# A change to a kernel

A Trainium2 kernel in raw Bass. Each change is traced through the code before it is run; then its result is given, and at the end why.

## The inputs

From the reference program:

~~~python
D_MODEL = 1024
BATCH = 1
SEQ = 512
DEPTH = 1
D_POOL = D_MODEL // 2
POOL_WINDOWS = (2, 4, 8, 16)
POOL_GROUP = D_POOL // len(POOL_WINDOWS)
D_GLA_V = D_MODEL // 2
GLA_HEADS = 4
GLA_DK = (D_GLA_V // 2) // GLA_HEADS
GLA_DV = D_GLA_V // GLA_HEADS
GLA_RANK = 16
GATE_NORM = 16.0
GLA_CHUNK = 64
D_IN = D_POOL + 2 * GLA_HEADS * GLA_DK + 2 * D_GLA_V + 2 * GLA_RANK
N_EXPERTS = 32
N_GROUPS = 4
EXPERTS_PER_GROUP = N_EXPERTS // N_GROUPS
TOP_K = 2
D_FF = 512
MOE_BLOCK = 512
EPS = 1e-6
kernel_name = "hybrid_pool_gla_groupmoe_adaln_encoder"
_drawn_inputs = setup_inputs
def setup_inputs(seed: int = 0) -> dict:
    key = jax.random.key(seed)
    ks = jax.random.split(key, 20)
    f32 = jnp.float32
    nrm = lambda k, shape, scale: jax.random.normal(k, shape, f32) * scale
    L, D = DEPTH, D_MODEL
    return {
        "x": nrm(ks[0], (BATCH, SEQ, D), 1.0),
        "c": nrm(ks[1], (BATCH, D), 1.0),
        "w_mod": nrm(ks[2], (L, D, 6 * D), 0.5 * D ** -0.5),
        "b_mod": nrm(ks[3], (L, 6 * D), 0.02),
        "w_in": nrm(ks[4], (L, D, D_IN), D ** -0.5),
        "w_pool": nrm(ks[5], (L, len(POOL_WINDOWS), POOL_GROUP, POOL_GROUP), POOL_GROUP ** -0.5),
        "pool_scale": 1.0 + nrm(ks[6], (L, D_POOL), 0.02),
        "w_gk_up": nrm(ks[7], (L, 2, GLA_RANK, GLA_HEADS * GLA_DK), GLA_RANK ** -0.5),
        "b_gk": nrm(ks[8], (L, 2, GLA_HEADS * GLA_DK), 0.1),
        "gla_norm_g": 1.0 + nrm(ks[9], (L, GLA_DV), 0.02),
        "w_out": nrm(ks[10], (L, D, D), D ** -0.5),
        "w_router": nrm(ks[11], (D, N_EXPERTS), D ** -0.5),
        "b_router": nrm(ks[12], (N_EXPERTS,), 0.01),
        "w1": nrm(ks[13], (L, N_EXPERTS, D, D_FF), D ** -0.5),
        "w3": nrm(ks[14], (L, N_EXPERTS, D, D_FF), D ** -0.5),
        "w2": nrm(ks[15], (L, N_EXPERTS, D_FF, D), D_FF ** -0.5),
        "final_g": 1.0 + nrm(ks[16], (D,), 0.02),
    }
def setup_inputs(seed=0):
    import zlib
    import numpy as np
    out = dict(_drawn_inputs(seed))
    spreads = {}
    factors = {'pool_scale': 5.452, 'b_gk': 4.255, 'gla_norm_g': 4.331, 'final_g': 2.869}
    for name, (base, spread) in spreads.items():
        noise = np.random.default_rng([zlib.crc32(name.encode()), seed]).standard_normal(out[name].shape)
        drawn = base * np.exp(spread * noise) if base else spread * noise
        out[name] = __import__('jax').numpy.asarray(drawn.astype(out[name].dtype))
    for name, factor in factors.items():
        out[name] = (out[name] * factor).astype(out[name].dtype)
    return out
~~~

## The kernel

This version passes the check below. Parts that the changes do not touch are left out, as marked.

~~~python
from contextlib import ExitStack
import numpy as np
import concourse.bass as bass
# ... lines 4 to 9 stand in the diff
AX_X = mybir.AxisListType.X
P = 128
D = 1024
S = 512
KD = D // P
NT = S // P
DG = 512
WINDOWS = (2, 4, 8, 16)
HEADS, DK, DV = 4, 64, 128
# ... lines 19 to 22 left out
E_N, G_N, EPG = 32, 4, 8
# ... lines 24 to 29 left out
UNIT = 4096
SLOTS = 8
# ... lines 32 to 37 left out
EXTRA_AHEAD = EXTRA_STEPS - EXTRA_UP + 1
A_AHEAD = Y_AHEAD = 2
SC = dict(c=(0, 8), bmod=(8, 24), pscale=(24, 28), bgk=(28, 32), ng=(32, 33), eps=(33, 34))
# ... lines 41 to 48 stand in the diff
    out, at, ed = [], 0, 0
    for w in WINDOWS:
        out.append((at, w // 2, ed))
        at += S + w - 1
# ... lines 53 to 55 left out
def constants():
    r = np.arange(P)
    cp = np.zeros((P, CP_N), np.float32)
    cp[:, 0:128] = np.eye(P)
    cp[:, 128:192] = np.arange(CAP)[None]
    cp[:, 192:200] = -CAP * np.arange(ROUNDS)[None]
    ct = np.zeros((P, CT_N), np.float32)
    ct[:, 0:512] = (np.arange(S) % CHUNK != 0)[None]
# ... lines 64 to 69 stand in the diff
    cm[:, 128:256] = same & (r[:, None] > r[None, :])
    ce = np.zeros((P, EDGE_N), np.float32)
    t = np.arange(S)
    for w, (_, _, ed) in zip(WINDOWS, POOL_AT):
        cnt = np.minimum(t - w // 2 + w - 1, S - 1) - np.maximum(t - w // 2, 0) + 1
# ... lines 75 to 79 left out
JOBS = ([f"mr{i}" for i in range(4)] + ["mcol"] + [f"xT{k}" for k in range(KD)]
        + [f"u{i}" for i in range(4)] + ["r", "q0", "q1", "k0", "k1"] + [f"gk{i}" for i in range(4)]
        + [f"v{i}" for i in range(4)] + [f"yp{i}" for i in range(4)] + [f"g{i}" for i in range(4)]
        + [f"m{a}{i + j}" for i in (4, 6) for a in "rb" for j in range(2)]
        + [f"att{d}{h}" for d in range(2) for h in range(HEADS)]
        + [f"kdt{d}{p}" for d in range(2) for p in range(2)]
# ... lines 86 to 94 stand in the diff
SU = {n: i for i, n in enumerate(STREAM)}
PRE_UNITS = len(STREAM)
SPLIT = ["u", "qk", "v", "g", "wo0", "wo1"]
DEPTH = 4
LAST_JOB = ["u3", "k1", "v3", "g3", "wo03", "wo13"]
OUT_SCALAR = ([f"mr{i}" for i in range(4)] + [f"xT{k}" for k in range(KD)]
              + [f"u{i}" for i in range(4)] + ["r", "q0", "q1", "k0", "k1"] + [f"gk{i}" for i in range(4)]
# ... lines 102 to 113 stand in the diff
def build(nc, A, out, g2_row, x1_row):
    ctx = ExitStack()
    with ctx:
        def sb(name, shape, dt=F32):
            return ctx.enter_context(nc.sbuf_tensor(name, shape, dt))
        def sem(name):
            return ctx.enter_context(nc.semaphore(name))
        first = (nc.sbuf_base + 63) // 64 * 64
        total = SLOTS * UNIT + 4 * UNIT + 3 * D + 960
        def place(name, at, shape, dt=F32):
# ... lines 124 to 130 stand in the diff
        YA = SLOTS * UNIT + 4 * UNIT
        ring = place("ring", 0, [P, SLOTS, UNIT])
        x1 = place("x1", X1, [P, NT, D])
        mid = place("mid", MID, [P, UNIT])
        low = place("low", LOW, [P, UNIT])
# ... lines 136 to 139 left out
        cat_hi = [place("pool_hi", MID + 2048, [P, 4, S], F32R), place("gla_hi", BIG, [P, 4, S], F32R)]
        cat_lo = [place("pool_lo", 5 * UNIT, [P, 4, S], F32R), place("gla_lo", 6 * UNIT, [P, 4, S], F32R)]
# ... lines 142 to 147 left out
        spread = place("spread", YA, [P, 3 * D])
# ... lines 149 to 152 left out
        extra_rows = place("extra_rows", YA, [P, D])
        y_lo = place("y_lo", YA + D, [P, D], F32R)
        slot_tok = place("slot_tok", YA + 2 * D, [P, 2, S], F32R)
        onehot_t = place("onehot", LOW, [P, NT, P], F32R)
        after = place("after", 4 * UNIT, [P, 2 * UNIT])
# ... lines 158 to 163 stand in the diff
            assert at[0] <= 960
            return keep[:, at[0] - n:at[0]]
        cp = take(CP_N)
        ident, iota, offs = cp[:, 0:128], cp[:, 128:192], cp[:, 192:200]
        cols = take(SC_N)
        col = {n: cols[:, a:b] for n, (a, b) in SC.items()}
        wrt = take(KD * E_N).rearrange("p (k e) -> p k e", k=KD)
# ... lines 171 to 176 left out
        count_i = take(PAIRS).bitcast(I32)
        modc = take(16)
        cs = take(KD)
        ssq = take(NT)
        rstd = take(NT)
# ... lines 182 to 188 stand in the diff
        v_s = scr[:, 2048:4096].rearrange("p (t c) -> p t c", t=NT)
        g_s = scr[:, 4096:6144].rearrange("p (h t) -> p h t", h=HEADS)
        up = scr[:, 4096:4096 + POOL_N]
# ... lines 192 to 202 stand in the diff
        rt_s, rt_sel, rt_a, rt_tmp = (rt[:, i * 128:(i + 1) * 128].rearrange("p (t e) -> p t e", t=NT) for i in range(4))
        rt_srt = rt[:, 512:640].rearrange("p (t g e) -> p t g e", t=NT, g=G_N)
        rt_gs, rt_goh = (rt[:, 640 + i * 16:656 + i * 16].rearrange("p (t g) -> p t g", t=NT) for i in range(2))
        rt_in, rt_oh1, rt_oh2 = (scr[:, 1024 + i * 32:1056 + i * 32].rearrange("p (t e) -> p t e", t=NT) for i in range(3))
# ... lines 207 to 210 left out
        acc = mid[:, :].rearrange("p (t n) -> p t n", t=NT)
# ... lines 212 to 219 left out
        cat = low[:, :].rearrange("p (k t) -> p k t", k=KD)
# ... lines 221 to 225 left out
        h2t = low[:, :].rearrange("p (k t) -> p k t", k=KD)
# ... lines 227 to 234 left out
        bank = [ctx.enter_context(nc.psum_tensor(f"bank{i}", [P, 512], F32)) for i in range(8)]
        def sems(names):
            return [sem(n) for n in names.split()]
        landed = [sem(f"landed{i}") for i in range(SLOTS)]
        x_in = [sem(f"x_in{t}") for t in range(NT)]
        cols_in, ident_in, keep_in, tmp_in, small_in, wr_in, bias_in = sems(
            "cols_in ident_in keep_in tmp_in small_in wr_in bias_in")
        job_done, out_scalar, out_vector = sems("job_done out_scalar out_vector")
        vector_chain, pool_chain = sems("vector_chain pool_chain")
        cs_ready, cb_ready, ssq_ready, std_ready, xn_ready = sems("cs_ready cb_ready ssq_ready std_ready xn_ready")
        h_parts, wr_parts, w_hi_ready, w_lo_ready, chunk_used = sems("h_parts wr_parts w_hi_ready w_lo_ready chunk_used")
        cat_hi_ready, cat_lo_ready, h2_hi_ready, h2_lo_ready, x1_saved = sems(
# ... lines 247 to 254 stand in the diff
        a_done, sil_ready, hid_ready, t_done, hidt_ready = sems(
# ... lines 256 to 261 stand in the diff
        w_mod, w_in, w_out = A["w_mod"][0], A["w_in"][0], A["w_out"][0]
        def rows(w):
            return w.rearrange("(k p) n -> p k n", p=P)
# ... lines 265 to 278 left out
        tail_x = ring[:, s0, :].rearrange("p (t n) -> p t n", t=NT)
        tail_g2, tail_fg = ring[:, s0 + 1, 0:D], ring[:, s0 + 1, D:2 * D]
# ... lines 281 to 294 left out
        def used_up(eng, n):
# ... lines 296 to 300 left out
            else:
                eng.wait_ge(job_done, JOB["mr" + name[1:]] + 1)
        @block.sync
        def _(sp):
# ... lines 305 to 320 left out
            for n in range(SLOTS):
                if n < PRE_SLOTS:
                    used_up(sp, [m for m in range(PRE_UNITS) if m % PRE_SLOTS == n][-1])
                elif n == PRE_SLOTS:
                    sp.wait_ge(job_done, JOB["wo13"] + 1)
                    sp.wait_ge(g2_saved, 16)
                elif n == 6:
                    sp.wait_ge(routed, 1)
                    sp.wait_ge(job_done, len(JOBS))
                    sp.wait_ge(out_vector, len(OUT_VECTOR))
# ... lines 331 to 355 left out
            sp.dma_start(tail_g2, g2_row.to_broadcast([P, D])).then_inc(tail_in, 16)
            sp.dma_start(tail_x, x1_row.rearrange("(t p) n -> p t n", p=P)).then_inc(tail_in, 16)
            sp.dma_start(tail_fg, A["final_g"].rearrange("(a n) -> a n", a=1).to_broadcast([P, D])).then_inc(tail_in, 16)
            out_r = out[0].rearrange("(t p) n -> p t n", p=P)
            for t in range(NT):
                sp.wait_ge(fin, t + 1)
                sp.dma_start(out_r[:, t, :], acc[:, t, :]).then_inc(stored, 16)
            sp.wait_ge(stored, 16 * NT)
        def full(eng, name):
            eng.wait_ge(job_done, JOB[name] + 1)
            return bank[JOB[name] % 8]
        def read_out(eng, name):
            if name in OUT_SCALAR:
                eng.wait_ge(out_scalar, OUT_SCALAR.index(name) + 1)
            else:
                eng.wait_ge(out_vector, OUT_VECTOR.index(name) + 1)
        @block.tensor
        def _(pe):
            mm = nc.tensor.matmul
            todo = iter(JOBS)
            def start(name):
                assert next(todo) == name, name
                j = JOB[name]
                if j >= 8:
                    read_out(pe, JOBS[j - 8])
                return bank[j % 8]
# ... lines 382 to 385 left out
            def mod_rows(i):
                b = start(f"mr{i}")
                w = slot_in(f"m{i}")
                for k in range(KD):
                    j = k % 4
                    last = mm(b[32 * j:32 * j + 32, :], cb[:, k, :], w[:, k, :], start=k < 4, stop=k >= 4,
                              tile_position=(0, 32 * j), skip_group_check=True)
                last.then_inc(job_done, 1)
# ... lines 394 to 401 left out
            last.then_inc(job_done, 1)
            for k in range(KD):
# ... lines 404 to 409 left out
                last.then_inc(job_done, 1)
# ... lines 411 to 415 left out
            def low_rank():
# ... lines 417 to 420 left out
                last.then_inc(job_done, 1)
            def product(unit_name, names, a_hi, a_lo, stationary_w, ready=None):
                banks = [start(n) for n in names]
                for k in range(KD):
                    c = KD * SPLIT.index(unit_name) + k
                    pe.wait_ge(w_hi_ready, c + 1)
                    pe.wait_ge(w_lo_ready, c + 1)
                    if ready is not None:
                        ready(k)
                    for i, b in enumerate(banks):
                        s_ = slice(i * P, (i + 1) * P)
                        if stationary_w:
                            last = three(b[:, :], a_hi[:, k, :], a_lo[:, k, :], w_hi[:, c % DEPTH, s_], w_lo[:, c % DEPTH, s_],
                                         k, k == KD - 1, True)
                        else:
                            ah, al = (a_hi[:, k], a_lo[:, k]) if unit_name[0] != "w" else (a_hi[k // 4][:, k % 4], a_lo[k // 4][:, k % 4])
                            last = three(b[:, :], ah[:, s_], al[:, s_], w_hi[:, c % DEPTH, :], w_lo[:, c % DEPTH, :],
                                         k, k == KD - 1, False)
                        if k == KD - 1:
                            last.then_inc(job_done, 1)
                    if k < KD - 1:
                        last.then_inc(chunk_used, 1)
# ... lines 443 to 466 left out
            for d in range(2):
                for pr in range(2):
                    b = [start(f"att{d}{2 * pr + hh}") for hh in range(2)]
                    pe.wait_ge(qe_ready, 2 * d + pr + 1)
                    for t in range(NT):
                        c = slice(t * P, (t + 1) * P)
                        for hh in range(2):
                            r = slice(hh * DK, (hh + 1) * DK)
                            last = mm(b[hh][:, c], ke[r, d, pr, c], qe[r, d, pr, c], start=True, stop=True)
                            if t == NT - 1:
                                last.then_inc(job_done, 1)
            for d in range(2):
                for pr in range(2):
# ... lines 480 to 484 left out
                    last.then_inc(job_done, 1)
            mod_pair(8)
            read_out(pe, "v3")
            for d in range(2):
                for pr in range(2):
                    read_out(pe, f"kdt{d}{pr}")
                    b = [start(f"upd{d}{pr}{par}") for par in range(2)]
                    for t in range(NT):
                        for hh in range(2):
                            for par in range(2):
# ... lines 495 to 499 left out
                                if t == NT - 1 and hh == 1:
                                    last.then_inc(job_done, 1)
            mod_pair(10)
            for pr in range(2):
# ... lines 504 to 506 left out
                for t in range(NT):
# ... lines 508 to 517 left out
                    for n, (d, ch, si) in enumerate(parts):
                        c = slice(ch * CHUNK, (ch + 1) * CHUNK)
                        for hh in range(2):
                            r = slice(hh * DK, (hh + 1) * DK)
# ... lines 522 to 555 stand in the diff
                    pe.wait_ge(h2_ready, t + 1)
                    for j in range(4):
                        k = 4 * hf + j
                        last = nc.tensor.transpose(b[:, j * P:(j + 1) * P], h2[:, t, k * P:(k + 1) * P], ident)
# ... lines 560 to 577 stand in the diff
            A1, A3, TB, Y0, Y1, G0, G1, CA = bank
            SUM_BANKS = (TB, CA, Y0, Y1)
            extra_n = pe.alloc_register("pe_extra_rounds")
# ... lines 581 to 729 left out
        def _(act):
# ... lines 731 to 750 left out
            def high_parts(c0, c1):
                for c in range(c0, c1):
                    n = SU[SPLIT[c // KD]]
                    if SPLIT[c // KD][0] == "w":
                        act.wait_ge(scaled, c - 4 * KD + 1)
                    elif c % KD == 0 or c == c0:
                        act.wait_ge(landed[n % PRE_SLOTS], 16 * (n // PRE_SLOTS + 1))
                    part_free(act, c)
                    nc.scalar.copy(w_hi[:, c % DEPTH, :], raw_chunk(c)).then_inc(w_hi_ready, 1)
            read_out(act, "mcol")
            for k in range(KD):
# ... lines 762 to 764 left out
                a(h_tmp[:, k % 2, :], b[:, :], ACT.Identity, bias=modc[:, k:k + 1], scale=modc[:, 8 + k:9 + k]).then_inc(out_scalar, 1)
# ... lines 766 to 769 left out
            for g in range(4):
                b = full(act, f"u{g}")
                o, left, _ = POOL_AT[g]
                nc.scalar.copy(up[:, o + left:o + left + S], b[:, :]).then_inc(out_scalar, 1)
            b = full(act, "r")
            nc.scalar.copy(r_t, b[0:2 * RANK, :]).then_inc(out_scalar, 1)
            high_parts(12, 20)
            for i, name in enumerate(("q0", "q1", "k0", "k1")):
                b = full(act, name)
                dst = (q_s, q_s, k_s, k_s)[i][:, i % 2, :]
                a(dst, b[:, :], ACT.Copy, scale=DK ** -0.5 if i < 2 else 1.0).then_inc(out_scalar, 1)
            for i in range(4):
                b = full(act, f"gk{i}")
                a(la[:, i // 2, i % 2, :], b[:, :], ACT.Identity, bias=col["bgk"][:, i:i + 1]).then_inc(out_scalar, 1)
# ... lines 784 to 788 left out
            for i in range(4):
                act.wait_ge(gate_exp, i + 1)
                a(bb[:, i // 2, i % 2, :], bb[:, i // 2, i % 2, :], ACT.Ln, bias=1.0).then_inc(softplus, 1)
            high_parts(24, 28)
            for g in range(4):
                b = full(act, f"yp{g}")
                a(cat[:, g, :], b[:, :], ACT.Copy, scale=col["pscale"][:, g:g + 1]).then_inc(out_scalar, 1)
            high_parts(28, 32)
            for h in range(HEADS):
                b = full(act, f"g{h}")
                a(g_s[:, h, :], b[:, :], ACT.Silu).then_inc(out_scalar, 1)
            act.wait_ge(b_ready, 4)
            def decays(i):
                d, pr = i // 2, i % 2
                a(qe[:, d, pr, :], bb[:, d, pr, :], ACT.Exp, scale=1.0 / GATE_NORM).then_inc(exp_ready, 1)
                a(ke[:, d, pr, :], bb[:, d, pr, :], ACT.Exp, scale=-1.0 / GATE_NORM).then_inc(exp_ready, 1)
                whole = bb[:, d, pr, :].rearrange("p (c n) -> p c n", n=CHUNK)[:, :, (CHUNK - 1) if d == 0 else 0]
                a(decay[:, i, :], whole, ACT.Exp, scale=1.0 / GATE_NORM).then_inc(exp_ready, 1)
            def mod_part(i):
                b = full(act, f"mr{i}")
                if i >= 6:
                    act.wait_ge(job_done, JOB[f"mb{i - 2}"] + 1)
# ... lines 811 to 818 stand in the diff
                    act.wait_ge(kd_ready, 4)
                nc.scalar.copy(kdtok[:, i // 2, i % 2, :, :].rearrange("p t c -> p (t c)"), b[:, :]).then_inc(out_scalar, 1)
            for i in range(8, 12):
                mod_part(i)
            def high_cat(k):
                nc.scalar.copy(cat_hi[k // 4][:, k % 4, :], cat[:, k, :]).then_inc(cat_hi_ready, 1)
            read_out(act, "yp3")
            act.wait_ge(job_done, JOB["upd111"] + 1)
            for k in range(4):
                high_cat(k)
            act.wait_ge(job_done, JOB["mb11"] + 1)
            act.wait_ge(g2_saved, 16)
# ... lines 831 to 856 stand in the diff
            A1, A3, TB, Y0, Y1, G0, G1, CA = bank
            extra_n = act.alloc_register("act_extra_rounds")
# ... lines 859 to 868 left out
            def gathered(q, buf, first=False):
# ... lines 870 to 873 left out
                nc.scalar.copy(slot_tok[:, buf, :], CA[:, :]).then_inc(pt_ready, 1)
                if not first:
                    act.wait_ge(yl_ready, 2 * q)
                nc.scalar.copy(w_slot[:, buf:buf + 1], A1[:, 0:1]).then_inc(w_ready, 1)
# ... lines 878 to 888 left out
            def pair(it, j, last_pair=False):
# ... lines 890 to 893 left out
                def extra_round(r):
# ... lines 895 to 900 left out
                    nc.scalar.copy(w_slot[:, nb:nb + 1], A1[:, 0:1]).then_inc(extra, 1)
# ... lines 902 to 907 left out
                    nc.scalar.copy(hid_t.rearrange("p k s -> p (k s)"), TB[:, :]).then_inc(extra, 1)
# ... lines 909 to 916 left out
                if last_pair:
                    act.wait_ge(c_done, 8 * p + 8)
                    for hf in range(2):
                        c = slice(hf * 512, (hf + 1) * 512)
                        act.wait_ge(end_ready, hf + 1)
                        nc.scalar.copy(y_hi[:, c], y_end[:, c]).then_inc(yh_ready, 1)
# ... lines 923 to 934 left out
            for t in range(NT):
                act.wait_ge(acc_done, 8 * PAIRS + 2 * t + 2)
                a(x1[:, t, :], acc[:, t, :], ACT.Square, accum_out=ssq[:, t:t + 1]).then_inc(fin_ssq, 1)
                act.wait_ge(fin_ssq, t + 1)
                a(rstd[:, t:t + 1], ssq[:, t:t + 1], ACT.Sqrt, bias=col["eps"], scale=1.0 / D).then_inc(fin_std, 1)
        @block.vector
        def _(dve):
            v = nc.vector
            n_chain = [0]
            def link(ins):
                n_chain[0] += 1
                ins.then_inc(vector_chain, 1)
                dve.wait_ge(vector_chain, n_chain[0])
            dve.wait_ge(cs_ready, 1)
            v.tensor_copy(cb, cs.unsqueeze(2).to_broadcast([P, KD, 32])).then_inc(cb_ready, 1)
            dve.wait_ge(std_ready, 1)
            link(v.reciprocal(rstd, rstd))
            for t in range(NT):
                v.tensor_scalar(xn[:, t, :], x1[:, t, :], rstd[:, t:t + 1], None, ALU.mult).then_inc(xn_ready, 1)
            b = full(dve, "mcol")
            link(v.tensor_tensor(modc, b[:, 0:16], col["bmod"], ALU.add))
            v.tensor_scalar(modc[:, 8:16], modc[:, 8:16], 1.0, None, ALU.add).then_inc(out_vector, 1)
            def low_weights(c0, c1):
                for c in range(c0, c1):
                    dve.wait_ge(w_hi_ready, c + 1)
                    v.tensor_tensor(w_lo[:, c % DEPTH, :], raw_chunk(c), w_hi[:, c % DEPTH, :].bitcast(F32),
                                    ALU.subtract).then_inc(w_lo_ready, 1)
# ... lines 962 to 972 left out
            low_weights(6, 20)
            for i in range(4):
                read_out(dve, f"gk{i}")
                y, t = la[:, i // 2, i % 2, :], bb[:, i // 2, i % 2, :]
# ... lines 977 to 982 stand in the diff
                link(v.scalar_tensor_tensor(y, y, 0.0, t, ALU.min, ALU.subtract))
                if i // 2 == 0:
                    ins = v.tensor_tensor_scan(t, reset, y, 0.0, ALU.mult, ALU.add)
                else:
                    ins = v.tensor_tensor_scan(t[:, ::-1], reset, y[:, ::-1], 0.0, ALU.mult, ALU.add)
                ins.then_inc(b_ready, 1)
            low_weights(24, 28)
            for t in range(NT):
                b = full(dve, f"v{t}")
                v.tensor_copy(v_s[:, t, :], b[:, :]).then_inc(out_vector, 1)
            low_weights(28, 32)
            read_out(dve, "k1")
            def decayed(i):
                d, pr = i // 2, i % 2
                dve.wait_ge(exp_ready, 3 * i + 3)
                v.tensor_tensor(qe[:, d, pr, :], qe[:, d, pr, :], q_s[:, pr, :], ALU.mult)
                v.tensor_tensor(ke[:, d, pr, :], ke[:, d, pr, :], k_s[:, pr, :], ALU.mult).then_inc(qe_ready, 1)
                dve.wait_ge(qe_ready, i + 1)
                v.tensor_tensor(kd[:, d, pr, :].rearrange("p (c n) -> p c n", n=CHUNK),
                                ke[:, d, pr, :].rearrange("p (c n) -> p c n", n=CHUNK),
                                decay[:, i, :].unsqueeze(2).to_broadcast([P, NCH, CHUNK]), ALU.mult).then_inc(kd_ready, 1)
            def mod_row(i):
                b = full(dve, f"mb{i}")
                c = slice((i % 2) * 512, (i % 2 + 1) * 512)
                bias = bias_b[:, (i - 4) * 512:(i - 3) * 512]
                if i < 10:
                    v.scalar_tensor_tensor((g1b, sh2b, sc2b)[(i - 4) // 2][:, c], b[:, :], 1.0 if i in (8, 9) else 0.0, bias,
# ... lines 1010 to 1022 stand in the diff
                for h in range(HEADS):
                    b = full(dve, f"att{d}{h}")
                    if d:
                        read_out(dve, f"att0{h}")
                    m = masks[:, d * P:(d + 1) * P].bitcast(I32).unsqueeze(1).to_broadcast([P, NT, P])
                    v.copy_predicated(att[:, h, :].rearrange("p (t i) -> p t i", t=NT), m,
                                      b[:, :].rearrange("p (t i) -> p t i", t=NT)).then_inc(out_vector, 1)
            mod_row(8)
            mod_row(9)
            for d in range(2):
                for pr in range(2):
# ... lines 1034 to 1039 left out
                    for i, n in enumerate(order):
# ... lines 1041 to 1043 left out
                        else:
                            s_in = st[d][:, pr, n - 1 if d == 0 else n, :]
                            ins = v.scalar_tensor_tensor(s_out, s_in, decay[:, 2 * d + pr, n:n + 1], upd(n), ALU.mult, ALU.add)
                        if i < NCH - 2:
                            link(ins)
                        else:
                            ins.then_inc(out_vector, 2)
            mod_row(10)
            mod_row(11)
            def low_cat(k):
                dve.wait_ge(cat_hi_ready, k + 1)
                v.tensor_tensor(cat_lo[k // 4][:, k % 4, :], cat[:, k, :], cat_hi[k // 4][:, k % 4, :].bitcast(F32),
                                ALU.subtract).then_inc(cat_lo_ready, 1)
            read_out(dve, "mb11")
# ... lines 1058 to 1075 stand in the diff
                return v.tensor_tensor(x1[:, t, c], x1[:, t, c], b[:, :], ALU.add).then_inc(out_vector, 1)
            for t in range(NT):
                residual(0, t)
            low_weights(44, 48)
            for t in range(NT):
                residual(1, t)
            for t in range(NT):
# ... lines 1083 to 1085 left out
                v.tensor_tensor(h2[:, t, :], h2[:, t, :], sh2b, ALU.add).then_inc(h2_ready, 1)
            dve.wait_ge(keep_in, 48)
            read_out(dve, "lg")
            gview = lambda z: z.rearrange("p t (g e) -> p t g e", g=G_N)
            big4 = [P, NT, G_N, EPG]
# ... lines 1091 to 1107 left out
            goh4 = rt_goh.unsqueeze(3).to_broadcast(big4)
            link(v.tensor_tensor(gview(rt_tmp), gview(rt_sel), goh4, ALU.mult))
            link(v.tensor_reduce(rt_in, gview(rt_tmp).rearrange("p t g e -> p t e g"), AX_X, ALU.add))
            link(v.tensor_tensor(rt_srt, rt_srt, goh4, ALU.mult))
            link(v.tensor_reduce(rt_t12, rt_srt[:, :, :, 0:2].rearrange("p t g e -> p t e g"), AX_X, ALU.add))
# ... lines 1113 to 1120 stand in the diff
            link(v.tensor_tensor(gwt[:, :, 0:E_N], gwt[:, :, 0:E_N], rt_m.unsqueeze(2).to_broadcast([P, NT, E_N]), ALU.mult))
            b = full(dve, "rk")
            v.scalar_tensor_tensor(rankm[:, :, 0:E_N], b[:, 0:NT * E_N].rearrange("p (t e) -> p t e", t=NT), 1.0, rt_a,
                                   ALU.add, ALU.mult).then_inc(out_vector, 1)
# ... lines 1125 to 1129 left out
            v.tensor_reduce(count_f, b[:, 0:E_N].rearrange("p (a e) -> p a e", e=2), AX_X, ALU.max).then_inc(out_vector, 1)
            read_out(dve, "cnt")
            v.tensor_copy(count_i, count_f).then_inc(routed, 1)
# ... lines 1133 to 1137 left out
            def one_hot(q, off, cols_ready, cols_count):
                v.tensor_scalar(rank_pair, rankm[:, :, bass.ds(2 * q, 2)], off, None, ALU.add).then_inc(cols_ready, 1)
# ... lines 1140 to 1156 left out
            for s_, n_ in ((a_done, A_AHEAD), (y_done, Y_AHEAD), (hid_ready, 1), (hidt_ready, 1), (pt_ready, 1),
                           (yh_ready, 2), (yl_ready, 2), (extra, EXTRA_AHEAD)):
                dve.sem_inc(s_, n_)
            dve.wait_ge(routed, 1)
            dve.wait_ge(job_done, len(JOBS))
            dve.wait_ge(out_scalar, len(OUT_SCALAR))
            dve.sem_inc(moe_init, 1)
            one_hot(0, 0.0, rank_cols, 1).then_inc(p_ready, 1)
            dve.wait_ge(moe_init, 3)
# ... lines 1166 to 1176 stand in the diff
                    dve.wait_ge(y_done, 2 * p + 1 + hf + Y_AHEAD)
                    v.scalar_tensor_tensor(y_end[:, c], (Y0, Y1)[hf][:, :], w_slot[:, j % 2:j % 2 + 1], tail_g2[:, c],
                                           ALU.mult, ALU.mult).then_inc(end_ready, 1)
                for hf in range(2):
# ... lines 1181 to 1186 stand in the diff
                    dve.wait_ge(pt_psum, p + 1)
                    one_hot(p + 1, 0.0, rank_cols, p + 2).then_inc(p_ready, 1)
                add_up(p, range(4))
                dve.wait_ge(a_done, 2 * p + 2 + A_AHEAD)
                dve.wait_ge(sil_ready, p + 1)
                v.tensor_tensor(hid, sil, A3[:, :], ALU.mult).then_inc(hid_ready, 1)
                add_up(p, range(4, 8))
                def extra_round(r):
# ... lines 1195 to 1202 left out
                    v.tensor_tensor(hid_x, sil, A3[:, :], ALU.mult).then_inc(extra, 1)
# ... lines 1204 to 1210 left out
                    if last_pair:
                        ins.then_inc(extra, 1)
                        dve.sem_inc(extra_vector, 1)
# ... lines 1214 to 1225 left out
                for j in range(PPI):
                    pair(it, j)
            for j in range(PPI):
# ... lines 1229 to 1234 stand in the diff
                dve.wait_ge(fin_std, t + 1)
                v.reciprocal(rstd[:, t:t + 1], rstd[:, t:t + 1]).then_inc(fin_rec, 1)
                dve.wait_ge(fin_rec, t + 1)
                v.scalar_tensor_tensor(acc[:, t, :], acc[:, t, :], rstd[:, t:t + 1], tail_fg,
                                       ALU.mult, ALU.mult).then_inc(fin, 1)
        @block.gpsimd
        def _(pool):
            g_ = nc.gpsimd
            n_chain = [0]
            def link(ins):
                n_chain[0] += 1
                ins.then_inc(pool_chain, 1)
                pool.wait_ge(pool_chain, n_chain[0])
            pool.wait_ge(job_done, JOB["mcol"] + 1)
            g_.memset(up, 0.0).then_inc(pads_zero, 1)
            pool.wait_ge(tmp_in, 16)
            for g, w in enumerate(WINDOWS):
# ... lines 1252 to 1266 left out
                g_.tensor_tensor(u, src[:, 0:S], u, ALU.subtract).then_inc(pooled, 1)
                pool.wait_ge(pooled, g + 1)
            pool.wait_ge(job_done, JOB["g3"] + 1)
            pool.dma_start(bias_b, A["b_mod"][:, 2 * D:6 * D].to_broadcast([P, 4 * D])).then_inc(bias_in, 16)
            pool.wait_ge(qe_ready, 4)
            g_.memset(scr[:, 0:2048], 0.0).then_inc(att_zero, 1)
            def with_g1(c0, c1):
                for c in range(c0, c1):
# ... lines 1275 to 1279 left out
                    g_.tensor_tensor(w, w, g1b[:, hf * 512:(hf + 1) * 512], ALU.mult).then_inc(scaled, 1)
# ... lines 1281 to 1287 left out
            pool.wait_ge(h2_ready, NT)
# ... lines 1289 to 1292 left out
            for t in range(NT):
                pool.wait_ge(h2_hi_ready, t + 1)
                g_.tensor_tensor(h2_lo[:, t, :], h2[:, t, :], h2_hi[:, t, :].bitcast(F32), ALU.subtract).then_inc(h2_lo_ready, 1)
# ... lines 1296 to 1301 stand in the diff
    from concourse import mybir as _mybir
    from concourse.bass_utils import run_bass_kernel_spmd as _run
    f32 = _np.float32
    z = {k: _np.asarray(v) for k, v in inputs.items()}
    cp, ct, cm, i32 = constants()
# ... lines 1307 to 1332 left out
~~~

## The check

Each version is built for the chip and then run in the instruction-level simulator with its race detector on. The run must end, and the outputs must be finite and agree with the reference within bounds. A version can fail by a data race, a semaphore race, a deadlock, NaN or inf, wrong values, a read of memory that it has not written, or a refusal by the build. The simulator fills memory that was never written with NaN and refuses most reads of bytes that still belong to an earlier tile. The race detector takes semaphore waits and drains, with what follows from them, as order. Queue order serves between TensorE's matmuls and transposes, except in the row-tile case below; on another engine it does not order a compute instruction's write after an earlier compute instruction's read, whatever the distance. It also counts as data races, when nothing orders them, two engines on one PSUM bank and 32-partition quadrant, reads included; two matmuls from different row tiles of one tiling mode into one bank and quadrant; and two Pool instructions in which different Q7 cores both read or both write the same 16 partitions, the cores being counted from each operand's start partition. A wait on an engine's compute instruction covers its earlier compute instructions. Most reads of SBUF or PSUM bytes last written under another tensor's name are refused, padding included.

## Change 1, to the kernel above

~~~diff
--- before.py
+++ after.py
@@ -4,6 +4,7 @@
 from concourse import mybir
 F32 = mybir.dt.float32
 F32R = mybir.dt.float32r
+BF16 = mybir.dt.bfloat16
 I32 = mybir.dt.int32
 ALU = mybir.AluOpType
 ACT = mybir.ActivationFunctionType
@@ -41,8 +42,8 @@
 SC_N = 34
 CP = dict(ident=(0, 128), iota=(128, 192), off=(192, 200))
 CP_N = 200
-CT = dict(reset=(0, 512), ones=(512, 640), sel=(640, 768), lower=(768, 896))
-CT_N = 896
+CT = dict(reset=(0, 512), ones=(512, 640), sel=(640, 768), lower=(768, 896), fold=(896, 928))
+CT_N = 928
 CM_N = 256
 CE_N = 2 * 26
 def pool_offsets():
@@ -64,6 +65,7 @@
     ct[:, 512:640] = 1.0
     ct[0::32, 640:768] = 1.0
     ct[:, 768:896] = r[:, None] < r[None, :]
+    ct[:, 896:928] = r[:, None] % E_N == np.arange(E_N)[None]
     cm = np.zeros((P, CM_N), np.float32)
     same = r[:, None] // CHUNK == r[None, :] // CHUNK
     cm[:, 0:128] = same & (r[:, None] <= r[None, :])
@@ -86,9 +88,9 @@
         + [f"m{a}{8 + j}" for a in "rb" for j in range(2)]
         + [f"upd{d}{p}{par}" for d in range(2) for p in range(2) for par in range(2)]
         + [f"m{a}{10 + j}" for a in "rb" for j in range(2)]
-        + [f"o{h}" for h in range(HEADS)] + ["ss"] + [f"rb{h}" for h in range(HEADS)]
+        + [f"o{h}" for h in range(HEADS)] + [f"rb{h}" for h in range(HEADS)]
         + [f"wo{hf}{t}" for hf in range(2) for t in range(NT)]
-        + [f"hT{t}{hf}" for t in range(NT) for hf in range(2)] + ["lg", "rk", "cnt"])
+        + [f"hT{t}{hf}" for t in range(NT) for hf in range(2)] + ["lgT", "lg", "rk", "cnt"])
 JOB = {n: i for i, n in enumerate(JOBS)}
 assert len(JOB) == len(JOBS)
 STREAM = (["m0", "m1", "m2", "m3", "u", "qk", "v", "g"] + [f"m{i}" for i in range(4, 12)] + ["wo0", "wo1"])
@@ -102,12 +104,12 @@
               + [f"yp{i}" for i in range(4)] + [f"g{i}" for i in range(4)]
               + [f"mr{i}" for i in range(4, 8)]
               + [f"kdt{d}{p}" for d in range(2) for p in range(2)]
-              + [f"mr{i}" for i in range(8, 12)] + ["ss"]
-              + [f"hT{t}{hf}" for t in range(NT) for hf in range(2)] + ["lg"])
+              + [f"mr{i}" for i in range(8, 12)] + [f"o{h}" for h in range(HEADS)]
+              + [f"hT{t}{hf}" for t in range(NT) for hf in range(2)] + ["lgT", "lg"])
 OUT_VECTOR = (["mcol"] + [f"v{i}" for i in range(4)] + [f"mb{i}" for i in range(4, 8)]
               + [f"att{d}{h}" for d in range(2) for h in range(HEADS)] + ["mb8", "mb9"]
               + [f"upd{d}{p}{par}" for d in range(2) for p in range(2) for par in range(2)]
-              + ["mb10", "mb11"] + [n for h in range(HEADS) for n in (f"o{h}", f"rb{h}")]
+              + ["mb10", "mb11"] + [f"rb{h}" for h in range(HEADS)]
               + [f"wo{hf}{t}" for hf in range(2) for t in range(NT)] + ["rk", "cnt"])
 assert sorted(OUT_SCALAR + OUT_VECTOR) == sorted(JOBS)
 PRE_USES = [len(range(i, PRE_UNITS, PRE_SLOTS)) if i < PRE_SLOTS else 0 for i in range(SLOTS)]
@@ -124,7 +126,7 @@
             n = 1
             for d_ in shape[1:]:
                 n *= d_
-            assert at + n <= total
+            assert at + n <= total or dt == BF16
             return nc.alloc_sbuf_tensor_at(name, shape, dt, offset=first + 4 * at)
         assert first + 4 * total <= nc.sbuf_usable_end
         X1, BIG, MID, LOW = (SLOTS * UNIT + i * UNIT for i in range(4))
@@ -158,6 +160,7 @@
         mrow = after[:, 0:1024].rearrange("p (a n) -> p a n", a=2)
         g2row = after[0:1, 1024:2048]
         bias_b = after[:, UNIT:2 * UNIT]
+        sq = after[:, UNIT + 2048:2 * UNIT].rearrange("p (h t) -> p h t", h=HEADS)
         at = [0]
         def take(n):
             at[0] += n
@@ -182,7 +185,6 @@
         b_rt = take(E_N)
         rank_pair = take(NT * 2).rearrange("p (t e) -> p t e", t=NT)
         decay = take(4 * NCH).rearrange("p (a c) -> p a c", a=4)
-        rst = take(NT * HEADS)
         scr = ring[:, 6:SLOTS, :].rearrange("p a n -> p (a n)")
         q_s = scr[:, 0:1024].rearrange("p (a t) -> p a t", a=2)
         k_s = scr[:, 1024:2048].rearrange("p (a t) -> p a t", a=2)
@@ -192,11 +194,16 @@
         modr = scr[:, 4096:6144]
         base = 4096 + POOL_N
         ct = scr[:, base:base + CT_N + EDGE_N]
-        reset, ones, sel, lower = ct[:, 0:512], ct[:, 512:640], ct[:, 640:768], ct[:, 768:896]
+        reset, ones, sel, lower, fold = (ct[:, a:b] for a, b in CT.values())
         edge = ct[:, CT_N:CT_N + EDGE_N]
         base += CT_N + EDGE_N
-        ta, tb = scr[:, base:base + 528], scr[:, base + 528:base + 1056]
-        base += 1056
+        ta, tb = spread[:, 2 * D:2 * D + 528], scr[:, base:base + 528]
+        rst = logits_t = tb[:, 0:512]
+        base += 528
+        flags = place("flags", 6 * UNIT + base, [P, 3, P], BF16)
+        lower_b, ones_b = flags[:, 0, :], flags[:, 1, :]
+        chosen_b = flags[:, 2, :].rearrange("p (t e) -> p t e", t=NT)
+        base += 192
         assert base <= 2 * UNIT
         att = scr[:, 0:2048].rearrange("p (h n) -> p h n", h=HEADS)
         rt = scr[:, 1280:2048]
@@ -247,8 +254,8 @@
             "cat_hi_ready cat_lo_ready h2_hi_ready h2_lo_ready x1_saved")
         pads_zero, pooled, neg_abs, gate_exp, softplus, b_ready = sems("pads_zero pooled neg_abs gate_exp softplus b_ready")
         exp_ready, qe_ready, kd_ready, att_zero = sems("exp_ready qe_ready kd_ready att_zero")
-        sq_ready, rst_ready, norm_gate, scaled, h2_ready, chosen, routed = sems(
-            "sq_ready rst_ready norm_gate scaled h2_ready chosen routed")
+        ss_done, ss_root, rst_ready, cat_ready, scaled, h2_ready, lgt_done, lgt_out, chosen, routed = sems(
+            "ss_done ss_root rst_ready cat_ready scaled h2_ready lgt_done lgt_out chosen routed")
         g2_saved, moe_init = sems("g2_saved moe_init")
         rank_cols, p_ready, gath, rows_ready, turned, xg_ready, pt_psum, pt_ready, w_ready = sems(
             "rank_cols onehot_ready gathered rows_ready turned xg_ready pt_psum pt_ready w_ready")
@@ -256,6 +263,7 @@
             "up_done sil_ready hid_ready hid_transposed hidt_ready")
         y_done, yh_ready, yl_ready, c_done, acc_done = sems("down_done yh_ready yl_ready combined acc_done")
         extra, extra_vector, extra_c = sems("extra_step extra_vector extra_combined")
+        fin_add, end_pool = sems("fin_add end_pool")
         end_ready, tail_in, fin_mul, fin_ssq, fin_std, fin_rec, fin, stored = sems(
             "end_ready tail_in fin_mul fin_ssq fin_std fin_rec fin stored")
         block = ctx.enter_context(nc.Block())
@@ -522,34 +530,46 @@
                             last = mm(b[hh][:, c], st[d][r, pr, si, :], qe[r, d, pr, c], start=False, stop=n == len(parts) - 1)
                             if t == NT - 1 and n == len(parts) - 1:
                                 last.then_inc(job_done, 1)
-            b = start("ss")
-            for h in range(HEADS):
-                pe.wait_ge(sq_ready, h + 1)
-                for t in range(NT):
-                    i = h * NT + t
-                    last = mm(b[:, i:i + 1], cat[:, 4 + h, t * P:(t + 1) * P], ones[:, 0:1], start=True, stop=True)
-            last.then_inc(job_done, 1)
-            pe.wait_ge(rst_ready, 1)
-            for h in range(HEADS):
-                b = start(f"rb{h}")
-                for t in range(NT):
-                    i = h * NT + t
-                    last = mm(b[:, t * P:(t + 1) * P], rst[:, i:i + 1].to_broadcast([P, P]), ident, start=True, stop=True)
-                last.then_inc(job_done, 1)
+            squares = bank[JOB["rb3"] % 8]
+            def sums_of_squares():
+                read_out(pe, "mb11")
+                for h in range(HEADS):
+                    read_out(pe, f"o{h}")
+                    last = mm(squares[32 * h:32 * h + 32, :], ones[:, 0:32], sq[:, h, :], start=True, stop=True,
+                              tile_position=(0, 32 * h), skip_group_check=True)
+                last.then_inc(ss_done, 1)
+            def norms_spread():
+                pe.wait_ge(rst_ready, 1)
+                for h in range(HEADS):
+                    b = norm_banks[h]
+                    r_ = slice(32 * h, 32 * h + 32)
+                    mm(b[:, :], sel[r_, :], rst[r_, :], start=True, stop=True, tile_position=(32 * h, 0)).then_inc(job_done, 1)
             def cat_parts(k):
                 pe.wait_ge(cat_hi_ready, k + 1)
                 pe.wait_ge(cat_lo_ready, k + 1)
+            def cat_parts_and_norms(k):
+                if k == 1:
+                    sums_of_squares()
+                elif k == 3:
+                    norms_spread()
+                cat_parts(k)
+            norm_banks = [start(f"rb{h}") for h in range(HEADS)]
             for hf in range(2):
-                product(f"wo{hf}", [f"wo{hf}{t}" for t in range(NT)], cat_hi, cat_lo, False, cat_parts)
+                product(f"wo{hf}", [f"wo{hf}{t}" for t in range(NT)], cat_hi, cat_lo, False,
+                        cat_parts if hf else cat_parts_and_norms)
             pe.wait_ge(keep_in, 48)
-            lg = bank[JOB["lg"] % 8]
+            lgt, lg = bank[JOB["lgT"] % 8], bank[JOB["lg"] % 8]
+            assert (JOB["lgT"] - 8, JOB["lg"] - 8) == (JOB["hT00"], JOB["hT01"])
             def router(t):
                 read_out(pe, f"hT{t}1")
                 for k in range(KD):
-                    last = mm(lg[:, t * E_N:(t + 1) * E_N], h2t[:, k, t * P:(t + 1) * P], wrt[:, k, :],
-                              start=k == 0, stop=k == KD - 1)
-                return last
-            assert JOB["lg"] - 8 == JOB["hT00"]
+                    j = k % 4
+                    last = mm(lgt[32 * j:32 * j + 32, t * P:(t + 1) * P], wrt[:, k, :], h2t[:, k, t * P:(t + 1) * P],
+                              start=k < 4, stop=k >= 4, tile_position=(0, 32 * j), skip_group_check=True)
+                last.then_inc(lgt_done, 1)
+            def logits(t):
+                pe.wait_ge(lgt_out, t + 1)
+                return mm(lg[:, t * E_N:(t + 1) * E_N], logits_t[:, t * P:(t + 1) * P], fold, start=True, stop=True)
             for t in range(NT):
                 for hf in range(2):
                     b = start(f"hT{t}{hf}")
@@ -560,18 +580,23 @@
                     last.then_inc(job_done, 1)
                 if t > 0:
                     router(t - 1)
+                if t > 1:
+                    logits(t - 2)
+            start("lgT")
+            router(NT - 1)
             start("lg")
-            router(NT - 1).then_inc(job_done, 1)
+            logits(NT - 2).then_inc(job_done, 1)
+            logits(NT - 1).then_inc(job_done, 1)
             b = start("rk")
             pe.wait_ge(chosen, 1)
             for t in range(NT):
                 for u in range(t + 1):
-                    last = mm(b[:, t * E_N:(t + 1) * E_N], lower if u == t else ones, rt_a[:, u, :],
+                    last = mm(b[:, t * E_N:(t + 1) * E_N], lower_b if u == t else ones_b, chosen_b[:, u, :],
                               start=u == 0, stop=u == t)
             last.then_inc(job_done, 1)
             b = start("cnt")
             for u in range(NT):
-                last = mm(b[:, 0:E_N], ones, rt_a[:, u, :], start=u == 0, stop=u == NT - 1)
+                last = mm(b[:, 0:E_N], ones_b, chosen_b[:, u, :], start=u == 0, stop=u == NT - 1)
             last.then_inc(job_done, 1)
             pe.wait_ge(out_vector, len(OUT_VECTOR))
             pe.wait_ge(out_scalar, len(OUT_SCALAR))
@@ -811,8 +836,7 @@
                 nc.scalar.copy(mrow[:, i % 2, :], b[:, :]).then_inc(out_scalar, 1)
             for i in range(4):
                 decays(i)
-            for i in range(4, 8):
-                mod_part(i)
+                mod_part(4 + i)
             for i in range(4):
                 b = full(act, f"kdt{i // 2}{i % 2}")
                 if i == 0:
@@ -831,26 +855,36 @@
             high_parts(32, 36)
             for h in range(HEADS):
                 b = full(act, f"o{h}")
-                a(cat[:, 4 + h, :], b[:, :], ACT.Square).then_inc(sq_ready, 1)
-            b = full(act, "ss")
-            a(rst, b[:, 0:NT * HEADS], ACT.Sqrt, bias=col["eps"], scale=1.0 / DV).then_inc(out_scalar, 1)
+                a(cat[:, 4 + h, :], b[:, :], ACT.Copy, scale=col["ng"])
+                a(sq[:, h, :], b[:, :], ACT.Square).then_inc(out_scalar, 1)
+            act.wait_ge(ss_done, 1)
+            a(rst, bank[JOB["rb3"] % 8][:, :], ACT.Sqrt, bias=col["eps"], scale=1.0 / DV).then_inc(ss_root, 1)
             for k in range(4, KD):
-                read_out(act, f"rb{k - 4}")
+                high_parts(4 * KD + k, 4 * KD + k + 1)
+                act.wait_ge(cat_ready, k - 3)
                 high_cat(k)
-            high_parts(36, 48)
+            high_parts(40, 48)
             for t in range(NT):
                 read_out(act, f"wo1{t}")
                 a(h2[:, t, :], x1[:, t, :], ACT.Square, accum_out=ssq[:, t:t + 1]).then_inc(ssq_ready, 1)
                 act.wait_ge(ssq_ready, NT + t + 1)
                 a(rstd[:, t:t + 1], ssq[:, t:t + 1], ACT.Sqrt, bias=col["eps"], scale=1.0 / D).then_inc(std_ready, 1)
             act.wait_ge(job_done, JOB["wo13"] + 1)
+            def partial_sums(t):
+                act.wait_ge(lgt_done, t + 1)
+                c = slice(t * P, (t + 1) * P)
+                nc.scalar.copy(logits_t[:, c], bank[JOB["lgT"] % 8][:, c]).then_inc(lgt_out, 1)
             for t in range(NT):
                 for hf in range(2):
                     b = full(act, f"hT{t}{hf}")
                     dst = h2t[:, 4 * hf:4 * hf + 4, t * P:(t + 1) * P]
                     nc.scalar.copy(dst, b[:, :].rearrange("p (k t) -> p k t", k=4)).then_inc(out_scalar, 1)
+                if t > 0:
+                    partial_sums(t - 1)
                 if t < NT - 1:
                     nc.scalar.copy(h2_hi[:, t, :], h2[:, t, :]).then_inc(h2_hi_ready, 1)
+            partial_sums(NT - 1)
+            act.sem_inc(out_scalar, 1)
             b = full(act, "lg")
             a(rt_s.rearrange("p t e -> p (t e)"), b[:, 0:NT * E_N], ACT.Sigmoid).then_inc(out_scalar, 1)
             nc.scalar.copy(h2_hi[:, NT - 1, :], h2[:, NT - 1, :]).then_inc(h2_hi_ready, 1)
@@ -977,6 +1011,8 @@
                 v.scalar_tensor_tensor(t, y, -1.0, y, ALU.mult, ALU.min).then_inc(neg_abs, 1)
             low_weights(20, 24)
             dve.wait_ge(tmp_in, 16)
+            v.tensor_copy(lower_b, lower)
+            v.tensor_copy(ones_b, ones)
             for i in range(4):
                 dve.wait_ge(softplus, i + 1)
                 y, t = la[:, i // 2, i % 2, :], bb[:, i // 2, i % 2, :]
@@ -1010,13 +1046,17 @@
                                            ALU.add, ALU.add).then_inc(out_vector, 1)
                 else:
                     v.tensor_tensor(g2row[:, c], b[0:1, :], bias[0:1, :], ALU.add).then_inc(out_vector, 1)
-            for i in range(4):
-                decayed(i)
             dve.wait_ge(h_parts, KD)
             dve.wait_ge(wr_parts, 1)
             dve.wait_ge(bias_in, 16)
-            for i in range(4, 8):
-                mod_row(i)
+            decayed(0)
+            decayed(1)
+            mod_row(4)
+            mod_row(5)
+            decayed(2)
+            decayed(3)
+            mod_row(6)
+            mod_row(7)
             dve.wait_ge(att_zero, 1)
             dve.wait_ge(small_in, 48)
             for d in range(2):
@@ -1058,18 +1098,17 @@
             for k in range(4):
                 low_cat(k)
             low_weights(32, 36)
-            read_out(dve, "ss")
+            dve.wait_ge(ss_root, 1)
             v.reciprocal(rst, rst).then_inc(rst_ready, 1)
             for h in range(HEADS):
-                b = full(dve, f"o{h}")
-                b2 = full(dve, f"rb{h}")
-                v.tensor_tensor(cat[:, 4 + h, :], b2[:, :], g_s[:, h, :], ALU.mult).then_inc(norm_gate, 1)
-                dve.wait_ge(norm_gate, h + 1)
-                v.scalar_tensor_tensor(cat[:, 4 + h, :], b[:, :], col["ng"], cat[:, 4 + h, :], ALU.mult, ALU.mult).then_inc(out_vector, 2)
-            for h in range(HEADS):
-                dve.wait_ge(cat_hi_ready, 4 + h + 1)
+                b = full(dve, f"rb{h}")
+                o_ = cat[:, 4 + h, :]
+                v.tensor_tensor(o_, b[:, :], o_, ALU.mult).then_inc(out_vector, 1)
+                read_out(dve, f"rb{h}")
+                v.tensor_tensor(o_, o_, g_s[:, h, :], ALU.mult).then_inc(cat_ready, 1)
+                low_weights(4 * KD + 4 + h, 4 * KD + 5 + h)
                 low_cat(4 + h)
-            low_weights(36, 44)
+            low_weights(40, 44)
             def residual(hf, t):
                 b = full(dve, f"wo{hf}{t}")
                 c = slice(hf * 512, (hf + 1) * 512)
@@ -1113,8 +1152,8 @@
             first_of(rt_oh1, rt_in, rt_t12[:, :, 0], EPG, iota_e)
             first_of(rt_oh2, rt_in, rt_t12[:, :, 1], EPG, iota_e, taken=rt_oh1)
             link(v.tensor_tensor(rt_oh1, rt_oh1, rt_oh2, ALU.add))
-            v.tensor_tensor(gview(rt_a), goh4, rt_oh1.unsqueeze(2).to_broadcast(big4), ALU.mult).then_inc(chosen, 1)
-            dve.wait_ge(chosen, 1)
+            link(v.tensor_tensor(gview(rt_a), goh4, rt_oh1.unsqueeze(2).to_broadcast(big4), ALU.mult))
+            v.tensor_copy(chosen_b, rt_a).then_inc(chosen, 1)
             link(v.tensor_tensor(gwt[:, :, 0:E_N], rt_a, rt_s, ALU.mult))
             link(v.tensor_reduce(rt_m, gwt[:, :, 0:E_N], AX_X, ALU.add))
             link(v.reciprocal(rt_m, rt_m))
@@ -1166,11 +1205,11 @@
             def at_the_end(p, j):
                 dve.wait_ge(tail_in, 48)
                 dve.wait_ge(acc_done, 8 * p + 8)
-                for t in range(NT):
+                for t in range(2):
                     v.tensor_tensor(acc[:, t, :], acc[:, t, :], tail_g2, ALU.mult).then_inc(fin_mul, 1)
-                for t in range(NT):
+                for t in range(2):
                     dve.wait_ge(fin_mul, t + 1)
-                    v.tensor_tensor(acc[:, t, :], acc[:, t, :], tail_x[:, t, :], ALU.add)
+                    v.tensor_tensor(acc[:, t, :], acc[:, t, :], tail_x[:, t, :], ALU.add).then_inc(fin_add, 1)
                 dve.wait_ge(w_ready, p + 1)
                 for hf in range(2):
                     c = slice(hf * 512, (hf + 1) * 512)
@@ -1181,6 +1220,7 @@
                     c = slice(hf * 512, (hf + 1) * 512)
                     dve.wait_ge(yh_ready, 2 * p + 3 + hf)
                     v.tensor_tensor(y_lo[:, c], y_end[:, c], y_hi[:, c].bitcast(F32), ALU.subtract).then_inc(yl_ready, 1)
+                dve.wait_ge(fin_add, 2)
             def pair(it, j, last_pair=False):
                 p = it * PPI + j
                 if not last_pair:
@@ -1229,6 +1269,8 @@
                 pair(ITERS - 1, j, j == PPI - 1)
             for g in range(8):
                 dve.wait_ge(c_done, 8 * PAIRS + g + 1)
+                if g >= 4:
+                    dve.wait_ge(end_pool, g // 2 - 1)
                 ins = add_group(g, SUM_BANKS[g % 4])
                 ins.then_inc(acc_done, 1)
             for t in range(NT):
@@ -1296,6 +1338,11 @@
             pool.wait_ge(h2_lo_ready, NT)
             pool.wait_ge(job_done, JOB["hT31"] + 1)
             g_.memset(mid[:, :], 0.0).then_inc(moe_init, 2)
+            pool.wait_ge(tail_in, 48)
+            pool.wait_ge(fin_mul, 1)
+            for t in range(2, NT):
+                link(g_.tensor_tensor(acc[:, t, :], acc[:, t, :], tail_g2, ALU.mult))
+                g_.tensor_tensor(acc[:, t, :], acc[:, t, :], tail_x[:, t, :], ALU.add).then_inc(end_pool, 1)
 def kernel(**inputs):
     import numpy as _np
     import concourse.bacc as _bacc
~~~

### Trace

1. The hunks, in order.
 - Constants: `BF16` is added. `CT` gains `fold` (896, 928), so `CT_N` is 928. `ct[:, 896:928]` is the mod-32 selector.
 - `JOBS`: "ss" goes and "lgT" comes before "lg". `OUT_SCALAR` takes o0..o3, lgT and lg. `OUT_VECTOR` keeps rb0..rb3.
 - Space: `sq` is in `after`, `ta` moves to `spread`, `tb` doubles as `rst` and `logits_t`, and `flags` holds BF16 masks. The old `rst` goes.
 - Semaphores: `ss_done`, `ss_root`, `cat_ready`, `lgt_done`, `lgt_out`, `fin_add` and `end_pool` are new.
 - Tensor: squares go into the rb3 bank by column tiles and norms are spread by row tiles. Router partial sums go into `lgt`, `fold` matmuls into `lg`, and rk/cnt use bf16.
 - Scalar: `mod_part(4 + i)` is interleaved with decays. Copy and Square run per o. `high_parts` is interleaved with `high_cat`, and `partial_sums` is new.
 - Vector: masks are copied to bf16, decayed/mod_row are reordered, the gate uses two multiplies, and the tail is split with Pool.
 - Pool: `acc` tiles 2 and 3 get their tail multiply and add.

2. Space in `scr`. POOL_N from the windows is 4*512 + 26 = 2074, and EDGE_N is taken as 52. Then base = 4096 + 2074 + 980 = 7150. `tb` is 7150..7678 and `flags` is 7678..7870, within 8192. 384 bf16 elements are 192 words, as the code adds. `flags` is written and read under its own name. `logits_t` ends at 7662, so it does not touch it. The slot 6 and 7 loads wait for `len(JOBS)`, after rk and cnt.

3. `ta` in `spread[:, 2D:2D+528]`. Its later writers are mod_row(6) and the first columns of mod_row(7), after `dve.wait_ge(bias_in, 16)`. That count comes from the bias DMA, which Pool issues after its wait for `pooled` 4, so after all pooling. Earlier tenants of those columns are in left-out lines, so nothing is concluded about them.

4. `sq` = `after[:, UNIT+2048:]` covers the bias rows of mod_row 8 to 11. Could the Square overwrite bias still being read? Before the o loop the Scalar queue has `act.wait_ge(g2_saved, 16)`. The save of `g2row` follows mod_row(11) by its purpose; the DMA itself is left out. `pool_lo` occupies the first 2048 words of slot 5, so the two are disjoint.

5. Job banks. Relative to j-8: o0..o3 map to the last four upd, rb0..rb3 to mr10, mr11, mb10, mb11, and wo00..wo03 to o0..o3. wo10..wo13 map to rb0..rb3. hT00..hT13 map to wo00..wo03, and hT20..hT31 to wo10..wo13. lgT maps to hT00, lg to hT01, which agrees with the assert. `squares` writes the rb3 bank after `read_out(pe, "mb11")`.

6. Squares. The four matmuls have K=128 and 32 columns at `tile_position=(0, 32 * h)`, each on its own quadrant. Scalar reads after `ss_done`. The spread uses K=32 row tiles at (32h, 0), each in a different bank, so row tiles never share one. `sel` has a one only in rows 0, 32, 64, 96, so each output equals row 32h of `rst`. Correct values.

7. Does the interleaving in wo0 hang?
 - PE k=0 uses c=32, after `start` of wo00..wo03 has waited for o0..o3, whose Scalar work follows `high_parts(32, 36)`.
 - Scalar waits `ss_done`, given at k=1. Vector, past `low_weights(32, 36)`, waits `ss_root`.
 - PE k=3 waits `rst_ready`. Scalar runs `high_parts(36, 37)` (chunk 32 is used), then waits `cat_ready` 1.
 - Vector gets rb0, gives `cat_ready` 1, does c=36 low, then waits `cat_hi_ready` 5. At c=39 chunk 35 is used at k=3, after the norms.
 Every wait has an earlier source. The chain advances.

8. Decay reordering. Vector now waits h_parts, wr_parts and bias_in before decayed(0). The bias DMA on Pool waits for g3 and comes before `pool.wait_ge(qe_ready, 4)`, so bias_in does not need decayed. mod_part(6) waits for mb4, which needs mrow of mr4 and the bank of yp2: both earlier on Scalar.

9. `act.sem_inc(out_scalar, 1)` is issued by the sequencer. Can it overtake hT31's increment? partial_sums(3) waits `lgt_done` 4, which router(3) gives after `read_out(pe, f"hT{t}1")` for t=3. The hT31 increment has landed, so this is no semaphore race.

10. Router flags. In quadrant j, k=j has start and k=j+4 accumulates. The Trainium skill's PSUM page says first_mm clears bits, not data, over bank × quadrant, so the next t leaves finished columns intact. job_done: logits(2) stands for lgT and logits(3) for lg; the count agrees.

11. Now the `lgt` bank between engines. Writer: router(t), on all four quadrants. Reader: `partial_sums(t)`, a Scalar copy of `bank[JOB["lgT"] % 8][:, c]` on all 128 partitions. Is router(1) ordered after partial_sums(0)?
 - PE t=1: hT10, hT11, then router(0), giving `lgt_done` 1.
 - Scalar t=1: copies hT10 and hT11 (with `out_scalar`), then partial_sums(0) waits `lgt_done` 1, reads columns 0..127 and gives `lgt_out` 1.
 - PE t=2: start hT20 and hT21 wait for wo10 and wo11 read out by Vector, and `h2_ready` 3 is from Vector. Then router(1) waits only for read_out hT11.
 The hT11 copy stands before partial_sums(0) on Scalar, so that wait does not cover the read. `logits(0)` has `pe.wait_ge(lgt_out, 1)`, but it is issued after router(1).

12. Do later trips close it? PE t=3 runs router(2) after logits(0), having seen `lgt_out` 1 only. partial_sums(1) needs `lgt_out` 2 and is still free. router(3) follows logits(1), which saw `lgt_out` 2. Its other waits are start("lgT") on hT00 and read_out hT31, and the hT31 copy precedes partial_sums(2) on Scalar. So partial_sums(2) is free too. The pairs (router(1), read 0), (router(2), read 1) and (router(3), read 2) all lack order.

13. Do the disjoint columns excuse it? The columns differ, but the bank and quadrants are the same. The skill's PSUM page says two engines on one bank × quadrant collide even at disjoint columns, and the stated check counts it as a data race. Vector's `h2_ready` gives no help: it depends on `std_ready`, set before any partial sum.

14. `lg` bank: logits(0) and logits(1) come after hT01 is read out, and Scalar reads only after full "lg". No conflict. rk and cnt take bf16 on both operands with 0/1 values. `chosen` is on the last Vector copy, which covers the mask copies before it.

15. Tail. Pool waits `fin_mul` 1, after Vector's `acc_done` wait. Its tiles 2 and 3 are disjoint from Vector's 0 and 1. Groups 4,5 wait `end_pool` 1 and groups 6,7 wait 2. This matches the Pool increments.

16. Weighing: spaces, job counts, the wo0 interleaving and the tail hold on the printed lines. The fault is the `lgT` bank, where the Scalar read of partial sum t and the Tensor write of router(t+1) have no wait between them, on three trips. The forecast is a data race on a PSUM bank, in the router phase.

Verdict before the run: it fails with a data race (chance of passing: 5 in 100).

### Result

The version was refused by the build.

~~~text
AssertionError: SBUF tensor flags_74 offset=145424 not aligned to 32
  line 1377, in kernel: build(nc, A, out, g2_row, x1_row)
  line 203, in build: flags = place("flags", 6 * UNIT + base, [P, 3, P], BF16)
  line 130, in place: return nc.alloc_sbuf_tensor_at(name, shape, dt, offset=first + 4 * at)
~~~

## Trying a fix

The message refuses `flags` at byte offset 145424, which is 4544 * 32 + 16. `place` passes `first + 4 * at`; `first` is a multiple of 64 and `6 * UNIT` is a multiple of 8 words, so `base` itself is 4 words past a multiple of 8. Step 2 checked only space and took 7678, which would leave remainder 6; a left-out length likely differs. The change set this off by giving `flags` its own tensor directly after `base += 528`. A repair must round `base` up to 8 words after `tb`, which moves no earlier view. The other new areas, `sq`, `ta`, `tb`, are views and carry no such rule. The build stopped before step 11's race on the `lgT` bank could show; `router(t)` must also wait for `lgt_out` t.

~~~diff
--- before.py
+++ after.py
@@ -200,5 +200,5 @@
         ta, tb = spread[:, 2 * D:2 * D + 528], scr[:, base:base + 528]
         rst = logits_t = tb[:, 0:512]
-        base += 528
+        base = (base + 528 + 7) // 8 * 8
         flags = place("flags", 6 * UNIT + base, [P, 3, P], BF16)
         lower_b, ones_b = flags[:, 0, :], flags[:, 1, :]
@@ -562,4 +562,6 @@
             assert (JOB["lgT"] - 8, JOB["lg"] - 8) == (JOB["hT00"], JOB["hT01"])
             def router(t):
+                if t > 0:
+                    pe.wait_ge(lgt_out, t)
                 read_out(pe, f"hT{t}1")
                 for k in range(KD):
~~~

Rounding makes the offset a multiple of 32 and adds at most 7 words; the end stays below 8192. The new wait puts every Scalar read of partial sum t-1 before the Tensor writes of `router(t)`. It cannot hang: that read needs `lgt_done` t and hT copies whose transposes are already issued. The remaining risk is an earlier tenant of the `ta` or `flags` space in left-out lines, or another hidden race, so the chance is good but not high. Chance of passing: 68 in 100.

The patched version passed the check.

The run confirms that the build accepts the address and that the two edits together pass the check; the version was not run on a chip. Rounding cures the refusal. Change 1, whose `router(t)` shares the `lgT` bank without the `lgt_out` wait, did not reach the simulator, so neither the race nor its cure is proven by itself. The wait gives up the overlap of `router(t)` with the preceding `partial_sums` copy. The try guessed at a left-out length for its remainder.

## Why change 1 failed

The deciding rule is the allocator's: a tensor placed by explicit address must start at a multiple of 32 bytes. It comes from the message. The Trainium skill's SBUF page gives a different rule, for operands: each must start at a multiple of its element size, which byte offset 145424 is for bf16. Before the change no printed tensor was placed at a running sum: `ring`, `mid`, `spread` and the others start at large round word counts, and everything laid out with `base` or `take` was a view.

The second rule was not tested by a run of its own. Two engines may not touch one PSUM bank and quadrant without order, even at disjoint columns. On the printed lines the `lgT` bank broke it, because the `lgt_out` waits stood in `logits`, issued after the next `router`. Before the change Scalar read the logits bank once, after all its matmuls.

On a chip. The build refuses this version, so no program exists and nothing reaches a chip.

The trace in hindsight. Step 2 added up `base`, and tested room, overlap and name, but never the start modulo anything; the printed rounding of `first` to 64 should have raised the question. Its pool and edge sizes were reconstructed, because their definitions are not printed, and the sum 7678 does not fit the message: the offset requires `base` to be 4 modulo 16, and 7678 is 14.

Steps 11 to 13 describe a second fault that stands on the printed lines, but the build stopped before it could show. Step 16 was wrong to rank this fault as the first one met, and wrong to say that the spaces hold. Step 5 names a job that does not exist, hT13: the four jobs that map to wo00..wo03 are hT00, hT01, hT10 and hT11.

To carry over. When a change places a tensor by explicit address at a running sum of sizes, reduce the byte offset modulo 32 as well as checking that it fits. A build refusal of this kind comes before any race.
